# Router top-k selection in `choose`: the membership mask is reduced straight from the one-hot tensor, ahead of the fp32 `chosen` mask

A Trainium2 kernel in raw Bass, reviewed for correctness before it was run.

## The reference

~~~python
import jax, jax.numpy as jnp
from jax import lax
import numpy as np
D_MODEL = 1024
BATCH = 1
SEQ = 256
DEPTH = 1
DEC_BATCH = 8
DEC_SEQ = 4
PAST_LEN = 2048
PAGE_SIZE = 128
LRU_WIDTH = D_MODEL
LRU_HEADS = 16
LRU_HEAD_DIM = LRU_WIDTH // LRU_HEADS
CONV_WIDTH = 4
LRU_C = 8.0
POOL_WIDTH = D_MODEL
POOL_WINDOWS = (2, 4, 8, 16)
POOL_GROUPS = len(POOL_WINDOWS)
POOL_GROUP_DIM = POOL_WIDTH // POOL_GROUPS
POOL_BUF = max(POOL_WINDOWS) - 1
N_EXPERTS = 32
TOP_K = 4
D_EXPERT = D_MODEL
SWIGLU_LIMIT = 7.0
SWIGLU_ALPHA = 1.702
PLE_DIM = 256
EPS = 1e-6
IN_COLS = LRU_WIDTH + POOL_WIDTH + 2 * D_MODEL
kernel_name = "hybrid_rglru_pool_moe_decode_step"
def rmsnorm(x, g):
    xf = x.astype(jnp.float32)
    y = xf * lax.rsqrt(jnp.mean(xf * xf, axis=-1, keepdims=True) + EPS)
    return (y * g.astype(jnp.float32)).astype(x.dtype)
def causal_conv(xa, buf, w, b):
    L = xa.shape[1]
    ext = jnp.concatenate([buf.astype(xa.dtype), xa], axis=1)
    out = b
    for k in range(CONV_WIDTH):
        out = out + ext[:, k:k + L] * w[k]
    return out, ext[:, -(CONV_WIDTH - 1):]
def rg_lru(xc, h0, pos, w_ra, b_ra, w_rx, b_rx, lam):
    B, L, W = xc.shape
    xh = xc.reshape(B, L, LRU_HEADS, LRU_HEAD_DIM)
    r = jax.nn.sigmoid((jnp.einsum('blhi,hij->blhj', xh, w_ra).reshape(B, L, W) + b_ra).astype(jnp.float32))
    ig = jax.nn.sigmoid((jnp.einsum('blhi,hij->blhj', xh, w_rx).reshape(B, L, W) + b_rx).astype(jnp.float32))
    log_a = -LRU_C * r * jax.nn.softplus(-lam.astype(jnp.float32))
    a = jnp.exp(log_a)
    mult = jnp.where((pos == 0)[None, :, None], 1.0, jnp.sqrt(-jnp.expm1(2.0 * log_a)))
    bterm = mult * ig * xc.astype(jnp.float32)
    bterm = bterm.at[:, 0].add(a[:, 0] * h0.astype(jnp.float32))
    def combine(lhs, rhs):
        a1, b1 = lhs
        a2, b2 = rhs
        return a1 * a2, a2 * b1 + b2
    _, h = lax.associative_scan(combine, (a, bterm), axis=1)
    return h.astype(xc.dtype), h[:, -1]
def pool_mix(xb, buf, pos, pool_w, pool_scale):
    B, L, W = xb.shape
    ext = jnp.concatenate([buf.astype(xb.dtype), xb], axis=1)
    extf = ext.astype(jnp.float32)
    cs = jnp.concatenate([jnp.zeros((B, 1, W), jnp.float32), jnp.cumsum(extf, axis=1)], axis=1)
    xbf = xb.astype(jnp.float32)
    outs = []
    for g, win in enumerate(POOL_WINDOWS):
        sl = slice(g * POOL_GROUP_DIM, (g + 1) * POOL_GROUP_DIM)
        tot = cs[:, POOL_BUF + 1:POOL_BUF + 1 + L, sl] - cs[:, POOL_BUF + 1 - win:POOL_BUF + 1 - win + L, sl]
        count = jnp.minimum(win, pos + 1).astype(jnp.float32)
        mixed = (tot / count[None, :, None] - xbf[..., sl]).astype(xb.dtype)
        outs.append(jnp.einsum('bld,de->ble', mixed, pool_w[g]))
    y = jnp.concatenate(outs, axis=-1) * pool_scale
    return y, ext[:, -POOL_BUF:]
def moe(u, w_router, b_router, w_gate_up, b_gate_up, w_down, b_down):
    B, L, D = u.shape
    t = u.reshape(B * L, D)
    logits = (t @ w_router + b_router).astype(jnp.float32)
    vals, idx = lax.top_k(logits, TOP_K)
    wts = jax.nn.softmax(vals, axis=-1)
    comb = jnp.einsum('tk,tke->te', wts, jax.nn.one_hot(idx, N_EXPERTS, dtype=jnp.float32)).astype(u.dtype)
    out = jnp.zeros_like(t)
    for e in range(N_EXPERTS):
        gu = t @ w_gate_up[e] + b_gate_up[e]
        gate = jnp.minimum(gu[:, :D_EXPERT], SWIGLU_LIMIT)
        up = jnp.clip(gu[:, D_EXPERT:], -SWIGLU_LIMIT, SWIGLU_LIMIT)
        h = (up + 1.0) * (gate * jax.nn.sigmoid(SWIGLU_ALPHA * gate))
        out = out + comb[:, e:e + 1] * (h @ w_down[e] + b_down[e])
    return out.reshape(B, L, D)
def layer(x, p, h0, conv_buf, pool_buf, pos0, i, g_mix, w_in, conv_w, conv_b, w_rg_a, b_rg_a, w_rg_x, b_rg_x,
          lru_lambda, pool_w, pool_scale, w_proj_a, w_proj_b, w_out, g_moe, w_router, b_router,
          w_gate_up, b_gate_up, w_down, b_down, g_ple, w_ple_gate, w_ple, g_ple_post):
    L = x.shape[1]
    pos = pos0 + jnp.arange(L, dtype=jnp.int32)
    u = rmsnorm(x, g_mix[i])
    z = u @ w_in[i]
    xa = z[..., :LRU_WIDTH]
    xb = z[..., LRU_WIDTH:LRU_WIDTH + POOL_WIDTH]
    ga = z[..., LRU_WIDTH + POOL_WIDTH:LRU_WIDTH + POOL_WIDTH + D_MODEL]
    gb = z[..., LRU_WIDTH + POOL_WIDTH + D_MODEL:]
    xc, conv_new = causal_conv(xa, conv_buf, conv_w[i], conv_b[i])
    ya, h_last = rg_lru(xc, h0, pos, w_rg_a[i], b_rg_a[i], w_rg_x[i], b_rg_x[i], lru_lambda[i])
    yb, pool_new = pool_mix(xb, pool_buf, pos, pool_w[i], pool_scale[i])
    merged = jax.nn.sigmoid(ga) * (ya @ w_proj_a[i]) + jax.nn.sigmoid(gb) * (yb @ w_proj_b[i])
    x = x + merged @ w_out[i]
    x = x + moe(rmsnorm(x, g_moe[i]), w_router[i], b_router[i], w_gate_up[i], b_gate_up[i], w_down[i], b_down[i])
    ple = rmsnorm(p @ w_ple[i], g_ple_post[i]) * jax.nn.sigmoid(rmsnorm(x, g_ple[i]) @ w_ple_gate[i])
    x = x + ple
    return x, h_last, conv_new, pool_new
def setup_inputs(seed: int = 0) -> dict:
    key = jax.random.key(seed)
    ks = iter(jax.random.split(key, 40))
    f32 = jnp.float32
    def nrm(shape, scale):
        return jax.random.normal(next(ks), shape, f32) * scale
    def gain(shape):
        return 1.0 + nrm(shape, 0.05)
    u = jax.random.uniform(next(ks), (DEPTH, LRU_WIDTH), f32, 0.9, 0.999)
    s = u ** (1.0 / LRU_C)
    lam = jnp.log(s) - jnp.log1p(-s)
    return {
        "x_prompt": nrm((BATCH, SEQ, D_MODEL), 1.0),
        "x_sample": nrm((DEC_BATCH, DEC_SEQ, D_MODEL), 1.0),
        "p_prompt": nrm((DEPTH, BATCH, SEQ, PLE_DIM), 1.0),
        "p_sample": nrm((DEPTH, DEC_BATCH, DEC_SEQ, PLE_DIM), 1.0),
        "state_lru_h": nrm((DEPTH, DEC_BATCH, LRU_WIDTH), 0.5),
        "state_conv": nrm((DEPTH, DEC_BATCH, CONV_WIDTH - 1, LRU_WIDTH), 1.0),
        "state_pool": nrm((DEPTH, DEC_BATCH, POOL_BUF, POOL_WIDTH), 1.0),
        "g_mix": gain((DEPTH, D_MODEL)),
        "w_in": nrm((DEPTH, D_MODEL, IN_COLS), D_MODEL ** -0.5),
        "conv_w": nrm((DEPTH, CONV_WIDTH, LRU_WIDTH), CONV_WIDTH ** -0.5),
        "conv_b": nrm((DEPTH, LRU_WIDTH), 0.01),
        "w_rg_a": nrm((DEPTH, LRU_HEADS, LRU_HEAD_DIM, LRU_HEAD_DIM), LRU_HEAD_DIM ** -0.5),
        "b_rg_a": nrm((DEPTH, LRU_WIDTH), 0.01),
        "w_rg_x": nrm((DEPTH, LRU_HEADS, LRU_HEAD_DIM, LRU_HEAD_DIM), LRU_HEAD_DIM ** -0.5),
        "b_rg_x": nrm((DEPTH, LRU_WIDTH), 0.01),
        "lru_lambda": lam,
        "pool_w": nrm((DEPTH, POOL_GROUPS, POOL_GROUP_DIM, POOL_GROUP_DIM), POOL_GROUP_DIM ** -0.5),
        "pool_scale": gain((DEPTH, POOL_WIDTH)),
        "w_proj_a": nrm((DEPTH, LRU_WIDTH, D_MODEL), LRU_WIDTH ** -0.5),
        "w_proj_b": nrm((DEPTH, POOL_WIDTH, D_MODEL), POOL_WIDTH ** -0.5),
        "w_out": nrm((DEPTH, D_MODEL, D_MODEL), D_MODEL ** -0.5),
        "g_moe": gain((DEPTH, D_MODEL)),
        "w_router": nrm((DEPTH, D_MODEL, N_EXPERTS), D_MODEL ** -0.5),
        "b_router": nrm((DEPTH, N_EXPERTS), 0.01),
        "w_gate_up": nrm((DEPTH, N_EXPERTS, D_MODEL, 2 * D_EXPERT), D_MODEL ** -0.5),
        "b_gate_up": nrm((DEPTH, N_EXPERTS, 2 * D_EXPERT), 0.01),
        "w_down": nrm((DEPTH, N_EXPERTS, D_EXPERT, D_MODEL), D_EXPERT ** -0.5),
        "b_down": nrm((DEPTH, N_EXPERTS, D_MODEL), 0.01),
        "g_ple": gain((DEPTH, D_MODEL)),
        "w_ple_gate": nrm((DEPTH, D_MODEL, D_MODEL), D_MODEL ** -0.5),
        "w_ple": nrm((DEPTH, PLE_DIM, D_MODEL), PLE_DIM ** -0.5),
        "g_ple_post": gain((DEPTH, D_MODEL)),
        "g_final": gain((D_MODEL,)),
    }
def reference(x_prompt, x_sample, p_prompt, p_sample, state_lru_h, state_conv, state_pool,
              g_mix, w_in, conv_w, conv_b, w_rg_a, b_rg_a, w_rg_x, b_rg_x, lru_lambda,
              pool_w, pool_scale, w_proj_a, w_proj_b, w_out, g_moe, w_router, b_router,
              w_gate_up, b_gate_up, w_down, b_down, g_ple, w_ple_gate, w_ple, g_ple_post, g_final):
    bp = x_prompt.shape[0]
    xp, xs = x_prompt, x_sample
    hp_l, cp_l, pp_l, hs_l, cs_l, ps_l = [], [], [], [], [], []
    for i in range(DEPTH):
        h0p = jnp.zeros((bp, LRU_WIDTH), jnp.float32)
        cb0p = jnp.zeros((bp, CONV_WIDTH - 1, LRU_WIDTH), xp.dtype)
        pb0p = jnp.zeros((bp, POOL_BUF, POOL_WIDTH), xp.dtype)
        xp, hp, cp, pp = layer(xp, p_prompt[i], h0p, cb0p, pb0p, 0, i, g_mix, w_in, conv_w, conv_b,
                               w_rg_a, b_rg_a, w_rg_x, b_rg_x, lru_lambda, pool_w, pool_scale,
                               w_proj_a, w_proj_b, w_out, g_moe, w_router, b_router, w_gate_up,
                               b_gate_up, w_down, b_down, g_ple, w_ple_gate, w_ple, g_ple_post)
        xs, hs, cs, ps = layer(xs, p_sample[i], state_lru_h[i], state_conv[i], state_pool[i], PAST_LEN, i,
                               g_mix, w_in, conv_w, conv_b, w_rg_a, b_rg_a, w_rg_x, b_rg_x, lru_lambda,
                               pool_w, pool_scale, w_proj_a, w_proj_b, w_out, g_moe, w_router, b_router,
                               w_gate_up, b_gate_up, w_down, b_down, g_ple, w_ple_gate, w_ple, g_ple_post)
        hp_l.append(hp.astype(x_prompt.dtype))
        cp_l.append(cp.astype(x_prompt.dtype))
        pp_l.append(pp.astype(x_prompt.dtype))
        hs_l.append(hs.astype(state_lru_h.dtype))
        cs_l.append(cs.astype(state_conv.dtype))
        ps_l.append(ps.astype(state_pool.dtype))
    y_prompt = rmsnorm(xp, g_final)
    y_sample = rmsnorm(xs, g_final)
    h_prompt = jnp.stack(hp_l)
    conv_prompt = jnp.stack(cp_l)
    pool_prompt = jnp.stack(pp_l)
    h_sample = jnp.stack(hs_l)
    conv_sample = jnp.stack(cs_l)
    pool_sample = jnp.stack(ps_l)
    return (y_prompt, y_sample, h_prompt, conv_prompt, pool_prompt, h_sample, conv_sample, pool_sample)
_drawn_inputs = setup_inputs
def setup_inputs(seed=0):
    import zlib
    import numpy as np
    out = dict(_drawn_inputs(seed))
    spreads = {}
    factors = {'b_rg_a': 8.0,
     'b_rg_x': 6.342,
     'b_gate_up': 8.0,
     'b_down': 8.0,
     'g_ple': 6.972,
     'g_ple_post': 2.887}
    for name, (base, spread) in spreads.items():
        noise = np.random.default_rng([zlib.crc32(name.encode()), seed]).standard_normal(out[name].shape)
        drawn = base * np.exp(spread * noise) if base else spread * noise
        out[name] = __import__('jax').numpy.asarray(drawn.astype(out[name].dtype))
    for name, factor in factors.items():
        out[name] = (out[name] * factor).astype(out[name].dtype)
    return out
~~~

## The kernel before

This version passed the check below.

Parts that the change does not touch are left out, as marked.

~~~python
from contextlib import ExitStack
import concourse.bass as bass
from concourse import mybir
ALU = mybir.AluOpType
ACT = mybir.ActivationFunctionType
AX = mybir.AxisListType
F32 = mybir.dt.float32
BF16 = mybir.dt.bfloat16
I32 = mybir.dt.int32
U32 = mybir.dt.uint32
P = 128
D = 1024
KC = D // P
SEQ = 256
DB, DS = 8, 4
NTOK = SEQ + DB * DS
TT = 3
ROWS = [128, 128, 32]
TAIL = 48
CONV = 4
PB = 15
PG = 4
WIN = [2, 4, 8, 16]
HIST = DB * (PB + 1 + CONV - 1)
SQUARE = 32
HIST_PAD = P + SQUARE
PLE = 256
EPS = 1e-6
NE = 32
TOPK = 4
CAP = 64
PASSES = -(-NTOK // CAP)
NCH = NE * PASSES
LIMIT, ALPHA = 7.0, 1.702
XA_W = (CONV - 1) + SEQ + DB * (CONV - 1 + DS)
XC_W = XA_W - (CONV - 1)
XB_W = PB + SEQ + DB * (PB + DS)
SLOTS = 8
FRONT = [("in", 0, 0), ("in", 2, 1), ("in", 4, 2), ("in", 1, 3), ("in", 3, 4), ("in", 5, 5),
         ("in", 6, 0), ("in", 7, 1), ("b", 0, 2), ("b", 1, 3), ("a", 0, 4), ("a", 1, 5),
         ("out", 0, 0), ("out", 1, 1)]
MOE_SLOT = [6, 7, 2, 3, 4, 5, 0, 1]
CHUNK = {("gate", 0): (0, 3, 0), ("gate", 1): (0, 3, 1), ("hT", 1): (0, 3, 2),
         ("up", 0): (1, 3, 0), ("up", 1): (1, 3, 1), ("out", 1): (1, 3, 2),
         ("hT", 0): (2, 2, 0), ("out", 0): (2, 2, 1)}
B_S, B_Y = 3, [4, 5, 6, 7, 3]
B_X = [4, 5, 6, 7]
FIRST_INPUTS = [(("xg", q), b) for q, b in enumerate(B_X)]
PAIRS = NE // 2
QUADS = NE // 4
LATE_QUAD = 4
LAST = NE - 4
OPENING = 2
AHEAD = {8: 0, 9: 1, 18: 1, 27: 1, 36: 1}
EXTRAS = len(AHEAD)
FIRST_LOADS = [3, 2]
TILES = [2, 0, 1]
RAW_BLOCKS = 2
WARM = [8, 2, 1]
HALVES = [(0, 0), (0, 1), (1, 0), (1, 1), (2, 0)]
QUARTERS, QW = 4, D // 4
GATE_PARTS = [(0, 0, 512), (0, 512, 1024), (2, 0, 256), (1, 0, 512), (1, 512, 768), (1, 768, 1024)]
LAST_PARTS = 3
GATE_LOADS, SMALL_LOADS = 4, 3
GU_PIECES, PIECES = KC // 2, KC // 2 + 2
QUAD_PIECES = 4 * PIECES
STREAM = [(2 * j + s, q) for j in range(2) for qs in (range(GU_PIECES), range(GU_PIECES, PIECES))
          for s in range(2) for q in qs]
BIAS_PARTS = 3
BIAS_ROWS = BIAS_PARTS * NE
V_GMIX, V_CW, V_CB, V_BRA, V_BRX, V_LAM, V_PS, V_GMOE, V_GPLE = 0, 8, 40, 48, 56, 64, 72, 80, 88
NVEC = 96
def ring_turn(n):
    return n - sum(k < n for k in AHEAD)
def held_before(n):
    if n in AHEAD:
        return max((k for k in AHEAD if k < n and AHEAD[k] == AHEAD[n]), default=None)
    at = ring_turn(n) - SLOTS
    return next((k for k in range(n) if k not in AHEAD and ring_turn(k) == at), None)
# ... lines 80 to 157 left out
def hybrid_layer(nc, x_prompt, x_sample, p_prompt, p_sample, state_lru_h, state_conv, state_pool,
# ... lines 159 to 165 left out
    with ctx:
        def sb(name, shape, dt=F32):
            return ctx.enter_context(nc.sbuf_tensor(name, shape, dt))
        def sem(name):
            return ctx.enter_context(nc.semaphore(name))
        ps = ctx.enter_context(nc.psum_tensor("ps", [P, 8, 512], F32))
# ... lines 172 to 214 left out
        wts = sb("wts", [P, TT, 8])
        chosen = sb("chosen", [P, TT, NE])
        member = sb("member", [P, TT, NE], BF16)
        comb = sb("comb", [P, TT, NE])
        pick_d = sb("pick_d", [P, 2, CAP], BF16)
# ... lines 220 to 236 left out
        W = KC * NTOK
# ... lines 238 to 247 left out
        sample_rows = flat_x[:, 2 * D:2 * D + QW].rearrange("p (c k) -> p k c", k=2)
        onehot = flat_x[:, 2 * D + QW:2 * D + QW + 384].rearrange("p (t k e) -> p t k e", t=TT, k=TOPK)
        weighted = flat_x[:, 2 * D + QW + 384:3 * D].rearrange("p (t k e) -> p t k e", t=TT, k=TOPK)
        below = sb("below", [P, PASSES])
# ... lines 252 to 317 left out
        sel_ahead = sem("sel_ahead")
        member_ready = sem("member_ready")
        passes_ready = sem("passes_ready")
        sel_ready = sem("sel_ready")
# ... lines 322 to 444 left out
        FRONT_IN = {"in": w_in[0], "a": w_proj_a[0], "b": w_proj_b[0], "out": w_out[0]}
# ... lines 446 to 586 left out
        def _(pool):
# ... lines 588 to 629 left out
            pool.dma_start(g_post_row, g_ple_post[0:1, :]).then_inc(g_post_landed, 16)
            quads, at = divmod(max(AHEAD), QUAD_PIECES)
            i, q = STREAM[at]
            pool.wait_ge(piece_used_up[q], 4 * quads + i + 1)
# ... lines 634 to 662 left out
        def _(pe):
# ... lines 664 to 789 left out
            def router_logits(t):
                M = min(ROWS[t], 64)
# ... lines 792 to 827 left out
            def for_quarters(out, block):
                for q in range(QUARTERS):
                    mm = pe.matmul(out[own_quarter(q), :], block, member[0:32, TT - 1, :], start=True, stop=True)
                return mm
            def tile_ranks(b, t, seen):
                if t == TT - 1:
                    return for_quarters(ps[:, b, t * NE:t * NE + NE], before[0:32, 0:32])
                for q in seen:
                    pe.matmul(ps[:, b, t * NE:t * NE + NE], ones[:], member[:, q, :],
                              start=(q == seen[0]), stop=False)
                return pe.matmul(ps[:, b, t * NE:t * NE + NE], before[:], member[:, t, :], start=not seen, stop=True)
            pe.wait_ge(member_ready, 2)
            ranks = begin("rank_ahead")
            for_quarters(ps[:, ranks, TT * NE:TT * NE + NE], expert_col[0:32, 0:32])
# ... lines 842 to 866 left out
            for q in range(3):
                gather_tile(q, 0)
            pe.wait_ge(member_ready, 3)
            b = begin("rank")
            tile_ranks(b, 1, [2, 0])
            for t in range(TT):
                mm = pe.matmul(ps[:, b, TT * NE:TT * NE + NE], ones[:], member[:, t, :],
                               start=(t == 0), stop=(t == TT - 1))
            mm.then_inc(filled[b], 1)
# ... lines 876 to 1398 left out
        def _(dve):
            step = Chain(dve, dve_step)
            V = nc.vector
# ... lines 1402 to 1430 left out
            for c in range(KC):
                wait_read(dve, ("uT", c))
                V.tensor_tensor(uT[:, c, :], rawT[:, c, :], rstd_row, ALU.mult).then_inc(u_scaled, 1)
            for n in range(1, RAW_BLOCKS):
                scale_raw_block(n)
            V.memset(xb[:, :, 0:PB], 0.0).then_inc(pads_set, 1)
            b = wait_filled(dve, "vec1")
            V.tensor_copy(vec[:, V_CW:NVEC], ps[:, b, V_CW:NVEC]).then_inc(emptied[b], 1)
            wait_read(dve, "vec1")
            lm = vec[:, V_LAM:V_LAM + KC]
            L = [lam[:, k, :] for k in range(12)]
            step.link(V.tensor_scalar(L[0], lm, -1.0, None, ALU.mult))
            V.tensor_tensor(L[1], lm, L[0], ALU.max).then_inc(lam_abs, 1)
            step.link(V.tensor_scalar(L[3], L[0], 0.0, None, ALU.max))
            def turn_squares(dst, src, rows, at, ks):
                for j in range(P // SQUARE):
                    own = slice(SQUARE * j, SQUARE * j + SQUARE)
                    last = V.transpose(dst[own, ks, at:at + SQUARE],
                                       src[rows, :].rearrange("p (k c) -> p k c", k=KC)[:, ks, own])
                return last
            def turn_histories(ks):
                for q in range(P // SQUARE):
                    last = turn_squares(hist, raw_hist, slice(SQUARE * q, SQUARE * q + SQUARE), SQUARE * q, ks)
                last.then_inc(hist_turned, 1)
            def softplus_rest():
                dve.wait_ge(lam_exp, 1)
                step.link(V.tensor_scalar(L[4], L[2], 2.0, None, ALU.add))
                step.link(V.reciprocal(L[5], L[4]))
                step.link(V.tensor_tensor(L[8], L[2], L[5], ALU.mult))
                step.link(V.tensor_tensor(L[9], L[8], L[8], ALU.mult))
                step.link(V.tensor_scalar(L[10], L[9], 1.0 / 17, None, ALU.mult))
                for m in range(15, 1, -2):
                    step.link(V.scalar_tensor_tensor(out=L[10], in0=L[10], scalar=1.0 / m, in1=L[9], op0=ALU.add,
                                                     op1=ALU.mult))
                step.link(V.scalar_tensor_tensor(out=L[11], in0=L[10], scalar=1.0, in1=L[8], op0=ALU.add, op1=ALU.mult))
                step.link(V.scalar_tensor_tensor(out=L[11], in0=L[11], scalar=2.0, in1=L[3], op0=ALU.mult, op1=ALU.add))
                V.tensor_scalar(L[6], L[11], -8.0, None, ALU.mult)
                V.tensor_scalar(L[7], L[11], 8.0, None, ALU.mult).then_inc(lam_set, 1)
            dve.wait_ge(conv_landed, 16)
            turn_squares(hist, raw_conv, slice(0, SQUARE), P, slice(0, KC)).then_inc(conv_turned, 1)
            def conv(p):
                for i in range(2):
                    wait_read(dve, ("z", 2 * p + i))
                if p:
                    dve.wait_ge(ya_ready, p)
                before_ = [0, 0]
                for k in range(CONV):
                    for i in range(2):
                        c = 2 * p + i
                        src = xa[:, p % 2, i * XA_W + k:i * XA_W + k + XC_W]
                        w = vec[:, V_CW + k * KC + c:V_CW + k * KC + c + 1]
                        if k == 0:
                            ins = V.tensor_scalar(xc[:, i, :], src, w, vec[:, V_CB + c:V_CB + c + 1],
                                                  ALU.mult, ALU.add)
                        else:
                            step.need(before_[i])
                            ins = V.scalar_tensor_tensor(out=xc[:, i, :], in0=src, scalar=w, in1=xc[:, i, :],
                                                         op0=ALU.mult, op1=ALU.add)
                        if k == CONV - 1 and i == 1:
                            ins.then_inc(xc_ready, 1)
                        else:
                            before_[i] = step(ins)
            def pooling(g):
                for i in range(2):
                    wait_read(dve, ("z", 8 + 2 * g + i))
                src, dst, spare = xb, s1, s2
                for lev in range(g + 1):
                    sh = 1 << lev
                    lo = 2 * sh - 1
                    step.link(V.tensor_tensor(dst[:, :, lo:], src[:, :, lo:], src[:, :, lo - sh:XB_W - sh], ALU.add))
                    src, dst, spare = dst, (spare if lev == 0 else src), None
                w = WIN[g]
                head = src[:, :, PB:PB + w - 1]
                step.link(V.scalar_tensor_tensor(out=head, in0=head, scalar=float(w),
                                                 in1=inv_count[:, 0:w - 1].unsqueeze(1).to_broadcast([P, 2, w - 1]),
                                                 op0=ALU.mult, op1=ALU.mult))
                if g:
                    wait_filled(dve, ("pool", g - 1, 1))
                V.scalar_tensor_tensor(out=mixed[:, :, 0:SEQ], in0=src[:, :, PB:PB + SEQ], scalar=1.0 / w,
                                       in1=xb[:, :, PB:PB + SEQ], op0=ALU.mult, op1=ALU.subtract)
                for i in range(2):
                    own = [prompt_samples(t[:, i, :], PB)[1][:, :, PB:] for t in (src, xb)]
                    last = V.scalar_tensor_tensor(out=mixed[:, i, SEQ:].rearrange("p (b t) -> p b t", b=DB),
                                                  in0=own[0], scalar=1.0 / w, in1=own[1],
                                                  op0=ALU.mult, op1=ALU.subtract)
                last.then_inc(mixed_ready, 1)
            def lru(p):
                dve.wait_ge(decay_ready, p + 1)
                sq = xa[:, p % 2, 0:2 * XC_W]
                flat = [t.rearrange("p c w -> p (c w)") for t in (a_, r_, i_, xc)]
                step.link(V.tensor_tensor(sq, flat[0], flat[0], ALU.mult))
                V.scalar_tensor_tensor(out=sq, in0=sq, scalar=1.0, in1=flat[1], op0=ALU.add, op1=ALU.mult) \
                    .then_inc(square_ready, 1)
                for i in range(4):
                    wait_read(dve, ("gate", p, i))
                step(V.tensor_tensor(flat[2], flat[2], flat[3], ALU.mult))
                step(V.memset(a_[:, :, SEQ:].rearrange("p c (b w) -> p c b w", b=DB)[:, :, :, CONV - 2:CONV - 1], 0.0))
                dve.wait_ge(mult_ready, p + 1)
                step(V.memset(xa[:, p % 2, :].rearrange("p (c w) -> p c w", c=2)[:, :, 0:CONV - 1], 0.0))
                step.link(V.memset(r_[:, :, 0:1], 1.0))
                step.link(V.tensor_tensor(flat[2], flat[2], flat[1], ALU.mult))
                step.link(V.tensor_copy(i_[:, :, SEQ:].rearrange("p c (b w) -> p c b w", b=DB)[:, :, :, CONV - 2],
                                        hist_h[:, 2 * p:2 * p + 2, :]))
                for i in range(2):
                    last = V.tensor_tensor_scan(out=xc[:, i, :], data0=a_[:, i, :], data1=i_[:, i, :], initial=0.0,
                                                op0=ALU.mult, op1=ALU.add)
                last.then_inc(h_scanned, 1)
            for p in range(4):
                conv(p)
                if p == 0:
                    dve.wait_ge(hist_landed, 16 * 2)
                    turn_histories(slice(0, 2))
                    softplus_rest()
                pooling(p)
                if p == 0:
                    turn_histories(slice(2, KC))
                lru(p)
            dve.wait_ge(small_landed, 16 * SMALL_LOADS)
            V.tensor_tensor(wrouter[:], wrouter[:], vec[:, V_GMOE:V_GMOE + KC].unsqueeze(2).to_broadcast([P, KC, NE]),
                            ALU.mult).then_inc(router_scaled, 1)
            dve.wait_ge(mixed_ready, PG)
            for i in range(BIAS_PARTS):
                rows = slice(NE * i, NE * i + NE)
                V.tensor_copy(expert_col[rows, 0:NE], ident[rows, rows])
                V.tensor_copy(expert_col[rows, NE:NE + 1], ident[rows, NE * i:NE * i + 1])
            step.link(V.tensor_tensor(fold[:, 0:32], ident[:, 0:32], ident[:, 32:64], ALU.add))
            step.link(V.tensor_tensor(fold[:, 0:32], fold[:, 0:32], ident[:, 64:96], ALU.add))
            step.link(V.tensor_tensor(fold[:, 0:32], fold[:, 0:32], ident[:, 96:128], ALU.add))
            for q in range(1, QUARTERS):
                last = V.tensor_copy(fold[:, own_quarter(q)], fold[:, 0:32])
            last.then_inc(fold_set, 1)
            dve.wait_ge(ya_ready, PG)
            V.tensor_copy(h_tail[:], ya[:, :, SEQ - 1::DS]).then_inc(h_kept, 1)
            for c in range(KC):
                b = wait_filled(dve, ("b", c))
                wait_read(dve, ("z", 24 + c))
                V.tensor_tensor(gb[:, c, :], gb[:, c, :], ps[:, b, 0:NTOK], ALU.mult).then_inc(emptied[b], 1)
            for c in range(KC):
                b = wait_filled(dve, ("a", c))
                wait_read(dve, ("z", 16 + c))
                V.tensor_tensor(ga[:, c, :], ga[:, c, :], ps[:, b, 0:NTOK], ALU.mult).then_inc(emptied[b], 1)
                wait_read(dve, ("a", c))
                V.tensor_tensor(ga[:, c, :], ga[:, c, :], gb[:, c, :], ALU.add).then_inc(merged_ready, 1)
                if c in (1, 3):
                    i = (c + 1) // 2
                    rows = BIAS_ROWS - NE * i
                    dve.wait_ge(bias_cast, i)
                    V.tensor_tensor(bias[0:rows, :], bias[0:rows, :], bias_parts[0:rows, :], ALU.subtract) \
                        .then_inc(bias_rest, 1)
            dve.wait_ge(x_back, 16 * (2 + QUARTERS))
            def turned(bank, t, h, at):
                if t == TT - 1:
                    return V.tensor_tensor(x2T[:, :, tok(t)].rearrange("p (q j) s -> p q j s", j=2),
                                           ps[:, bank, 0:2 * P].rearrange("p (j q s) -> p q j s", j=2, q=QUARTERS),
                                           vec[:, at:at + KC].rearrange("p (q j) -> p q j", j=2).unsqueeze(3)
                                           .to_broadcast([P, QUARTERS, 2, 32]), ALU.mult)
                return V.tensor_tensor(x2T[:, 4 * h:4 * h + 4, tok(t)], ps[:, bank, :].rearrange("p (c t) -> p c t", c=4),
                                       vec[:, at + 4 * h:at + 4 * h + 4].unsqueeze(2).to_broadcast([P, 4, P]), ALU.mult)
            def quarter_mean(g, bank):
                return V.tensor_scalar(stat[:, g, 1, 2:3], ps[:, bank, 0:1], 1.0 / D, EPS, ALU.mult, ALU.add)
            def add_out(half, t):
                b = wait_filled(dve, ("out", half, t))
                own = tile_columns(t, half)
                x_half = x1[t][:, own]
                V.tensor_tensor(x_half, x_half, ps[:, b, 0:own.stop - own.start], ALU.add).then_inc(emptied[b], 1)
            def factor_of(t, at):
                dve.wait_ge(roots[1], at + 1)
                step.link(V.reciprocal(stat[:, 1, 3, t:t + 1], stat[:, 1, 2, t:t + 1]))
            def mean_of(t, at):
                if t == TT - 1:
                    b = wait_filled(dve, ("sum", 1))
                    quarter_mean(1, b).then_inc(emptied[b], 1)
                    return
                dve.wait_ge(squares[1], at + 1)
                mean(1, P, slice(t, t + 1))
            def choose(t, at):
                R = ROWS[t]
                b = turns["logits"][0]
                if at == TT - 1:
                    wait_filled(dve, "logits")
                else:
                    dve.wait_ge(logits_ready, at + 1)
                ins = V.scalar_tensor_tensor(out=logits[0:R, t, :], in0=ps[0:R, b, t * NE:t * NE + NE],
                                             scalar=stat[0:R, 1, 3, t:t + 1], in1=brouter[0:R, :],
                                             op0=ALU.mult, op1=ALU.add)
                if at == TT - 1:
                    ins.then_inc(emptied[b], 1)
                    wait_read(dve, "logits")
                else:
                    step.link(ins)
                step.link(V.max(top[0:R, t, :], logits[0:R, t, :]))
                step.link(V.max_index(topi[0:R, t, :], top[0:R, t, :], logits[0:R, t, :]))
                step.link(V.tensor_copy(topf[0:R, t, :], topi[0:R, t, :]))
                step.link(V.tensor_tensor(onehot[:, t, :, :], iota_cap[:, 0:NE].unsqueeze(1).to_broadcast([P, TOPK, NE]),
                                          topf[:, t, 0:TOPK].unsqueeze(2).to_broadcast([P, TOPK, NE]), ALU.is_equal))
                step.link(V.tensor_reduce(chosen[:, t, :], onehot[:, t, :, :].rearrange("p k e -> p e k"), AX.X,
                                          ALU.add))
                V.tensor_copy(member[:, t, :], chosen[:, t, :]).then_inc(member_ready, 1)
                V.tensor_scalar(wts[0:R, t, 6:7], top[0:R, t, 0:1], -1.0, None, ALU.mult).then_inc(top_ready, 1)
            def column(buf, t, n):
                return buf[:, t, n:n + 1] if isinstance(n, int) else buf[:, t, bass.ds(n, 1)]
            def select_tile(t, n):
                for i in range(2):
                    last = V.tensor_scalar(sel[t][:, CAP * i:CAP * i + CAP], iota_slot[:], column(slot, t, n + i),
                                           stat[:, 1, 3, t:t + 1], ALU.is_equal, ALU.mult)
                return last
            def slots_of(name, tiles):
                b = wait_filled(dve, name)
                return V.scalar_tensor_tensor(out=slot[:, tiles, 0:NE],
                                              in0=ps[:, b, 0:TT * NE].rearrange("p (t e) -> p t e", t=TT)[:, tiles, :],
                                              scalar=1.0, in1=chosen[:, tiles, :], op0=ALU.add, op1=ALU.mult)
            def pick_expert(dst, e, scaled=False):
                col = expert_col[0:BIAS_ROWS, bass.ds(e, 1)] if not isinstance(e, int) else expert_col[0:BIAS_ROWS, e:e + 1]
                if scaled:
                    return V.tensor_scalar(dst[0:BIAS_ROWS, :], col.to_broadcast([BIAS_ROWS, CAP]), 1.0, None, ALU.mult)
                return V.tensor_copy(dst[0:BIAS_ROWS, :], col.to_broadcast([BIAS_ROWS, CAP]))
            pick_expert(pick_gu[:, 0, :], 0).then_inc(pick_gu_ready, 1)
            add_out(0, 2)
            add_out(0, 0)
            mean_of(2, 0)
            factor_of(2, 0)
            add_out(1, 0)
            choose(2, 0)
            mean_of(0, 1)
            factor_of(0, 1)
            add_out(0, 1)
            choose(0, 1)
            dve.wait_ge(squares[1], 3)
            step.link(V.tensor_scalar(half_sums[:, 0:1], half_sums[:, 0:1], 1.0 / D, EPS, ALU.mult, ALU.add))
            b = wait_filled(dve, "rank_ahead")
            step.link(V.tensor_copy(chosen[:, TT - 1, :], ps[:, b, TT * NE:TT * NE + NE]))
            slots_of("rank_ahead", slice(0, TT, 2)).then_inc(emptied[turns["rank_ahead"][0]], 1)
            wait_read(dve, "rank_ahead")
            select_tile(2, 0)
            select_tile(0, 0).then_inc(sel_ahead, 1)
            add_out(1, 1)
            b = wait_filled(dve, ("xT", 1, 1))
            V.tensor_copy(xT_last[:, 4:8, :], ps[:, b, :].rearrange("p (c t) -> p c t", c=4)).then_inc(emptied[b], 1)
            dve.wait_ge(squares[1], 4)
            V.tensor_scalar(stat[:, 1, 1, 1:2], half_sums[:, 1:2], 1.0 / D, half_sums[:, 0:1], ALU.mult, ALU.add) \
                .then_inc(means[1], 1)
            factor_of(1, 2)
            choose(1, 2)
            dve.wait_ge(member_ready, TT)
            step.link(slots_of("rank", slice(1, 2)))
            select_tile(1, 0).then_inc(sel_ready, 1)
            b = turns["rank"][0]
            dve.wait_ge(gain_landed, 16)
            def take_inputs(q):
                b = wait_filled(dve, ("xg", q))
                own = slice(2 * q, 2 * q + 2)
                gains = gain_pairs[:, own].unsqueeze(2).unsqueeze(3).to_broadcast([P, 2, 2, CAP])
                V.tensor_tensor(xg[:, own, :, :], ps[:, b, 0:2 * P].rearrange("p (c i s) -> p c i s", c=2, i=2), gains,
                                ALU.mult).then_inc(emptied[b], 1)
            take_inputs(0)
            take_inputs(1)
            dve.wait_ge(wts_raw, TT)
            step.link(V.reciprocal(wts[:, :, 5:6], wts[:, :, 4:5]))
            step.link(V.tensor_tensor(wts[:, :, 0:TOPK], wts[:, :, 0:TOPK], wts[:, :, 5:6].to_broadcast([P, TT, TOPK]),
                                      ALU.mult))
            step.link(V.tensor_tensor(weighted, onehot, wts[:, :, 0:TOPK].unsqueeze(3)
                                      .to_broadcast([P, TT, TOPK, NE]), ALU.mult))
            V.tensor_reduce(comb[:], weighted.rearrange("p t k e -> p t e k"), AX.X, ALU.add).then_inc(comb_ready, 1)
            dve.wait_ge(comb_ready, 1)
            step(V.tensor_copy(slot[:, :, NCH:NCH + 4], slot[:, :, LAST:NE]))
            V.tensor_reduce(passes_f[0:1, 0:1], ps[0:1, b, TT * NE:TT * NE + NE], AX.X, ALU.max) \
                .then_inc(emptied[b], 1)
            wait_read(dve, "rank")
            for c in range(PASSES - 1, 0, -1):
                at = LAST + NE * (c - 1)
                first = NE - LAST if c == 1 else 0
                step.link(V.tensor_scalar(slot[:, :, at + first:at + NE], slot[:, :, first:NE], float(-CAP * c), None,
                                          ALU.add))
            step.link(V.tensor_scalar(slot[:, :, LAST:NE], slot[:, :, 0:NE - LAST], float(-CAP), None, ALU.add))
            take_inputs(2)
            take_inputs(3)
            step.link(V.tensor_scalar(below[0:1, :], iota_pass[0:1, :], passes_f[0:1, 0:1], None, ALU.is_lt))
            step.link(V.tensor_reduce(passes_f[0:1, 1:2], below[0:1, :], AX.X, ALU.add))
            step.link(V.tensor_reduce(passes_f[0:1, 2:3], below[0:1, 1:PASSES], AX.X, ALU.add))
            V.tensor_copy(passes_i[0:1, 0:2], passes_f[0:1, 1:3]).then_inc(passes_ready, 1)
            def gathered(m, late):
                for j, b in enumerate(B_X):
                    dve.wait_ge(filled[b], inputs_gathered(b, m, late))
                    own = slice(2 * j, 2 * j + 2)
                    gains = gain_pairs[:, own].unsqueeze(2).unsqueeze(3).to_broadcast([P, 2, 2, CAP])
                    V.tensor_tensor(xg[:, own, :, :], ps[:, b, 0:2 * P].rearrange("p (c i s) -> p c i s", c=2, i=2), gains,
                                    ALU.mult).then_inc(emptied[b], 1)
            def add_pair(m, late, final=False):
                for t, h in HALVES[-1:] + HALVES[:-1]:
                    bank = pair_bank(t, h)
                    dve.wait_ge(filled[bank], sums_before(bank, m, late, final) + 1)
                    own = tile_columns(t, h)
                    x_half = x2[t][:, own]
                    V.tensor_tensor(x_half, x_half, ps[:, bank, 0:own.stop - own.start], ALU.add) \
                        .then_inc(emptied[bank], 1)
            def scale_embedding():
                for h in (2, 0, 1):
                    wait_read(dve, ("spread", h))
                dve.wait_ge(roots[2], 1)
                step.link(V.reciprocal(stat[:, 2, 3, :], stat[:, 2, 2, :]))
                for t in range(TT):
                    n, gains = (D, g_post) if t < TT - 1 else (QW, g_post_q)
                    step(V.scalar_tensor_tensor(out=ple[:, t, 0:n], in0=ple[:, t, 0:n], scalar=stat[:, 2, 3, t:t + 1],
                                                in1=gains, op0=ALU.mult, op1=ALU.mult))
            def swiglu(m, s):
                b = chunk_filled(dve, "gate", m, s)
                V.tensor_scalar(gate, ps[:, b, :], LIMIT, None, ALU.min).then_inc(emptied[b], 1)
                b = chunk_filled(dve, "up", m, s)
                V.tensor_scalar(up, ps[:, b, :], LIMIT, -LIMIT, ALU.min, ALU.max).then_inc(emptied[b], 1)
                dve.wait_ge(sig_ready, m * 2 + (s + 1))
                V.tensor_tensor(gate, gate, sg, ALU.mult).then_inc(swish_ready, 1)
                dve.wait_ge(swish_ready, m * 2 + (s + 1))
                chunk_read(dve, "up", m, s)
                V.scalar_tensor_tensor(out=up, in0=up, scalar=1.0, in1=gate, op0=ALU.add, op1=ALU.mult) \
                    .then_inc(hidden_ready, 1)
            def quad(Q, e0, late, embeds=False, ends=False):
                for j in range(2):
                    m, n, e = Q * 2 + j, Q * 4 + 2 * j, e0 + 2 * j
                    first, final = isinstance(m, int) and m == 0, ends and j == 1
                    if not first:
                        chunk_filled(dve, "out", m - 1, 1)
                    pick_expert(pick_gu[:, 1, :], e + 1, scaled=True).then_inc(pick_gu_ready, 1)
                    for s in range(2):
                        pick_expert(pick_d[:, s, :], e + s, scaled=True).then_inc(pick_d_ready, 1)
                    if not final:
                        for t in TILES:
                            last = select_tile(t, n + 2)
                        last.then_inc(sel_ready, 1)
                    for q in range(2):
                        for t in range(TT):
                            last = V.tensor_scalar(sel_w[:, t, CAP * q:CAP * q + CAP], iota_slot[:],
                                                   column(slot, t, n + q), column(comb, t, e + q),
                                                   ALU.is_equal, ALU.mult)
                    last.then_inc(sel_w_ready, 1)
                    swiglu(m, 0)
                    if not final:
                        pick_expert(pick_gu[:, 0, :], e + 2).then_inc(pick_gu_ready, 1)
                    if not first:
                        if isinstance(m, int) and m == 1:
                            dve.wait_ge(x1_copied, 2)
                            dve.wait_ge(row_copied, 1)
                        if embeds and j == 1:
                            b = wait_filled(dve, ("sum", 2))
                            quarter_mean(2, b).then_inc(emptied[b], 1)
                            mean(2, P, slice(0, 2))
                        add_pair(m, 2 if embeds and j == 1 else late)
                    if embeds and j == 1:
                        scale_embedding()
                    swiglu(m, 1)
                    if not final:
                        gathered(m + 1, 1 + j if embeds else late)
            quad(0, 0, 0)
            dve.wait_ge(passes_ready, 1)
            more = dve.value_load(passes_i[0:1, 1:2], min_val=0, max_val=PASSES - 1)
            step.link(V.tensor_scalar(slot[:, :, bass.ds(more * NE + LAST, NE - LAST)], slot[:, :, NCH:NCH + 4], 0.0, None,
                                      ALU.add))
            with dve.Fori(1, LATE_QUAD) as Q:
                quad(Q, Q * 4, 0)
            quad(LATE_QUAD, LATE_QUAD * 4, 0, embeds=True)
            with dve.Fori(LATE_QUAD + 1, QUADS - 1) as Q:
                quad(Q, Q * 4, 2)
            with dve.If(more > 0):
                with dve.Fori(0, more) as c:
                    with dve.Fori(0, QUADS) as q4:
                        quad(c * QUADS + q4 + (QUADS - 1), q4 * 4, 2)
            quad(more * QUADS + (QUADS - 1), LAST, 2, ends=True)
            b = chunk_filled(dve, "out", more * PAIRS + (PAIRS - 1), 1)
            V.tensor_copy(o_pair[CAP:2 * CAP, 512:1024], ps[CAP:2 * CAP, b, :]).then_inc(emptied[b], 1)
            add_pair(more * PAIRS + PAIRS, 2, final=True)
            for t, h in HALVES[-1:] + HALVES[:-1]:
                b = wait_tail_filled(dve, ("x2T", t, h))
                turned(b, t, h, V_GPLE).then_inc(t_emptied[b], 1)
            dve.wait_ge(squares[3], TT)
            mean(3, P, slice(0, 2))
            b = wait_tail_filled(dve, ("sum", 3))
            quarter_mean(3, b).then_inc(t_emptied[b], 1)
            dve.wait_ge(roots[3], 1)
            V.reciprocal(stat[:, 3, 3, :], stat[:, 3, 2, :]).then_inc(x2_squared, 1)
            dve.wait_ge(g_last_landed, 16 * (1 + QUARTERS))
            def tile_factor(t):
                if t == 0:
                    dve.wait_ge(squares[4], 1)
                    mean(4, P, slice(0, 1))
                    dve.wait_ge(roots[4], 1)
                else:
                    b = wait_tail_filled(dve, ("sum", 4))
                    quarter_mean(4, b).then_inc(t_emptied[b], 1)
                    dve.wait_ge(roots[4], 2)
                return V.reciprocal(stat[:, 4, 3, t:t + 1], stat[:, 4, 2, t:t + 1])
            def add_square_sum(at, dst):
                dve.wait_ge(squares[4], 3 + at)
                rest = EPS if at == 0 else last_sums[:, at - 1:at]
                return V.tensor_scalar(dst, last_sums[:, at:at + 1], 1.0 / D, rest, ALU.mult, ALU.add)
# ... lines 1824 to 1846 left out
_INS = ["x_prompt", "x_sample", "p_prompt", "p_sample", "state_lru_h", "state_conv", "state_pool", "g_mix", "w_in",
# ... lines 1848 to 1850 left out
_OUTS = [(1, SEQ, D), (DB, DS, D), (1, 1, D), (1, 1, CONV - 1, D), (1, 1, PB, D),
         (1, DB, D), (1, DB, CONV - 1, D), (1, DB, PB, D)]
def kernel(**inputs):
# ... lines 1854 to 1859 left out
    for name in _INS:
        a = _np.ascontiguousarray(inputs[name])
        arrays[f"in_{name}"] = a
        args.append(nc.dram_tensor(f"in_{name}", a.shape, _mybir.dt.from_np(a.dtype), kind="ExternalInput").ap())
    for i, shape in enumerate(_OUTS):
        args.append(nc.dram_tensor(f"out_{i}", shape, F32, kind="ExternalOutput").ap())
# ... lines 1866 to 1869 left out
~~~

## The change

The rank matmuls on the tensor engine wait only for the bf16 `member` mask, which used to be a copy of `chosen` made after a linked reduction. The change reduces the one-hot tensor directly into `member` and signals `member_ready` at once, taking one reduction and one same-engine wait out of the path to the ranks. `max` serves for the bf16 result because the entries are 0 or 1. The fp32 `chosen` mask follows in the shadow of the tensor engine's work, stepped on the vector engine's chain.

~~~diff
--- before.py
+++ after.py
@@ -1622,11 +1622,11 @@
                 step.link(V.max_index(topi[0:R, t, :], top[0:R, t, :], logits[0:R, t, :]))
                 step.link(V.tensor_copy(topf[0:R, t, :], topi[0:R, t, :]))
                 step.link(V.tensor_tensor(onehot[:, t, :, :], iota_cap[:, 0:NE].unsqueeze(1).to_broadcast([P, TOPK, NE]),
                                           topf[:, t, 0:TOPK].unsqueeze(2).to_broadcast([P, TOPK, NE]), ALU.is_equal))
-                step.link(V.tensor_reduce(chosen[:, t, :], onehot[:, t, :, :].rearrange("p k e -> p e k"), AX.X,
-                                          ALU.add))
-                V.tensor_copy(member[:, t, :], chosen[:, t, :]).then_inc(member_ready, 1)
+                ranked = onehot[:, t, :, :].rearrange("p k e -> p e k")
+                V.tensor_reduce(member[:, t, :], ranked, AX.X, ALU.max).then_inc(member_ready, 1)
+                step(V.tensor_reduce(chosen[:, t, :], ranked, AX.X, ALU.add))
                 V.tensor_scalar(wts[0:R, t, 6:7], top[0:R, t, 0:1], -1.0, None, ALU.mult).then_inc(top_ready, 1)
             def column(buf, t, n):
                 return buf[:, t, n:n + 1] if isinstance(n, int) else buf[:, t, bass.ds(n, 1)]
             def select_tile(t, n):
~~~

## The check

The check is the build for the chip, then a run in the instruction-level simulator with its race detector on. The run must end, and the outputs must be finite and agree with the reference within bounds. The ways it can end:

A. it passes
B. a data race: two accesses to the same memory (SBUF, PSUM or DRAM) that nothing orders, a PSUM bank conflict among them
C. a semaphore race: a wait that different increments can meet, or an increment or clear that is not ordered with a wait and can change what the wait sees
D. deadlock or hang: instructions wait on each other for ever, whether the build finds the cycle, the simulator stops, or the run times out
E. NaN or inf turns up in an output or on the way
F. wrong values: finite, but they differ from the reference by more than the check allows
G. a read of memory that was never written or still holds another tile's data, or an access out of bounds
H. the build refuses the kernel: no space, an operand or instruction that the hardware rules do not allow, or a check of the builder such as low-precision accumulation
I. the chip stops the program with an error

## The review, before the run

**What the chain does.** `Chain` is not shown, but its use fixes its meaning. `step.link(ins)` increments `dve_step` and then waits for it, since dependent instructions follow it directly. `step(ins)` only increments and returns a number for `step.need`. In `conv`, two alternating columns are still held by `step.need(before_[i])`, although another vector instruction lies between writer and reader. So this program does not count program order on the vector engine as ordering for a read after write. The Trainium skill's VectorE page agrees that the drain between two instructions is no visibility fence. It measured one intervening instruction to be enough on silicon, but that is not a semaphore order.

**`member`, written by DVE and read by PE.** The new reduce reads `onehot` after a linked write and carries `then_inc(member_ready, 1)`. There is one increment per `choose`, three in all, in the order tile 2, 0, 1. PE waits for 2 before "rank_ahead" and for 3 before "rank". Counts and producer are right.

**`member` values.** The four top indices of a row differ, so `max` and `add` over k both give 0 or 1, exact in bf16. All 128 partitions are still written, so the matmuls over `member[:, q, :]` see no unwritten rows. An fp32 source with a bf16 output is a legal VectorE conversion. A low-precision check should object to `add`, not `max`, but its text is not shown, so a small chance of a refusal remains.

**`chosen`, tile 2.** It is written by the stepped reduce in `choose(2, 0)`. It is overwritten by `step.link(V.tensor_copy(chosen[:, TT - 1, :], ...))`. In between, `factor_of(0, 1)` and the links in `choose(0, 1)` wait for higher `dve_step` values, which include the reduce. Safe.

**`chosen`, tile 0.** It is written in `choose(0, 1)` and read by `slots_of("rank_ahead", slice(0, TT, 2))`. The link on `half_sums[:, 0:1]` and the link on the `chosen` copy both come before that read. Safe.

**`chosen`, tile 1: the least trusted place.** After `choose(1, 2)` the code runs:

- `step(V.tensor_reduce(chosen[:, t, :], ranked, AX.X, ALU.add))`, with no wait
- `V.tensor_scalar(wts[0:R, t, 6:7], ...)`, incrementing `top_ready`
- `dve.wait_ge(member_ready, TT)`
- `step.link(slots_of("rank", slice(1, 2)))`, which reads `chosen[:, 1, :]` as `in1`

The candidate waits before that read:

- `member_ready` reaching 3 proves that the `member` reduce finished. That reduce now precedes the `chosen` reduce, so it says nothing about the latter. Before the change, the signalling copy came after a linked `chosen`.
- `wait_filled(dve, "rank")` inside `slots_of` depends on PE, whose gate for this tile is `pe.wait_ge(member_ready, 3)`. It carries the same knowledge and no more.
- `top_ready` is incremented after the `chosen` reduce, but DVE waits on its apparent consequence, `wts_raw`, only after `take_inputs(1)`.
- The link around `slots_of` waits after that instruction has been issued.

So nothing orders the write of `chosen[:, 1, :]` before its read by the next dependent instruction. The accesses cover the same 128 partitions and 32 columns. The unwaited `dve_step` increment is a signal of that write which could have been used directly. A race detector that forces the waits seen elsewhere should report this pair. In practice the PE round trip probably makes the value correct, so a race report is likelier than wrong numbers.

**Other points.** `onehot` is read twice in `choose` and not rewritten for that tile; `weighted` occupies separate columns. The `dve_step` increment goes through the chain's own counter, so later links stay consistent. There is no new wait, so no deadlock. PSUM use is unchanged.

Chances: A 0.07, B 0.83, C 0.01, D 0.01, E 0.01, F 0.02, G 0.01, H 0.04, I 0.00.

Forecast: B.

## The result

The version failed with a data race.

~~~text
RaceCondition: Single-core race (core 0)
READ(chosen) without proper synchronization with prior op WRITE(chosen) which is DVE instruction #279, but this READ is only synchronized with DVE instructions through #278.
Prior Instruction I-6507 : DVE TensorReduce out=[dt.float32@chosen_set+32:[[96, 128], [1, 32]]] in=[dt.float32@x_tok_set+2432:[[3072, 128], [1, 32], [32, 4]]] op=AluOpType.add axis=AxisListType.X  update:S[dve_step]++1
Current Instruction I-6511 : DVE TensorScalarPtr wait:S[psum_filled3]>=8 out=[dt.float32@slot_set+164:[[492, 128], [1, 32]]] in=[dt.float32@ps_set+1568:[[4096, 128], [1, 32]], 1, dt.float32@chosen_set+32:[[96, 128], [1, 32]]] op0=AluOpType.add reverse0=False op1=AluOpType.mult reverse1=False apply_transpose=False is_tensor_scalar_addr=False is_scalar_tensor_tensor=True is_tensor_tensor_scan=False negate_second_output=False  update:S[dve_step]++1
~~~

## The repair

A later version passed the same check. Against the failing version:

~~~diff
--- before.py
+++ after.py
@@ -1619,19 +1619,19 @@
                 else:
                     step.link(ins)
                 step.link(V.max(top[0:R, t, :], logits[0:R, t, :]))
                 step.link(V.max_index(topi[0:R, t, :], top[0:R, t, :], logits[0:R, t, :]))
                 step.link(V.tensor_copy(topf[0:R, t, :], topi[0:R, t, :]))
                 step.link(V.tensor_tensor(onehot[:, t, :, :], iota_cap[:, 0:NE].unsqueeze(1).to_broadcast([P, TOPK, NE]),
                                           topf[:, t, 0:TOPK].unsqueeze(2).to_broadcast([P, TOPK, NE]), ALU.is_equal))
                 ranked = onehot[:, t, :, :].rearrange("p k e -> p e k")
                 V.tensor_reduce(member[:, t, :], ranked, AX.X, ALU.max).then_inc(member_ready, 1)
-                step(V.tensor_reduce(chosen[:, t, :], ranked, AX.X, ALU.add))
+                step.link(V.tensor_reduce(chosen[:, t, :], ranked, AX.X, ALU.add))
                 V.tensor_scalar(wts[0:R, t, 6:7], top[0:R, t, 0:1], -1.0, None, ALU.mult).then_inc(top_ready, 1)
             def column(buf, t, n):
                 return buf[:, t, n:n + 1] if isinstance(n, int) else buf[:, t, bass.ds(n, 1)]
             def select_tile(t, n):
                 for i in range(2):
                     last = V.tensor_scalar(sel[t][:, CAP * i:CAP * i + CAP], iota_slot[:], column(slot, t, n + i),
                                            stat[:, 1, 3, t:t + 1], ALU.is_equal, ALU.mult)
                 return last
             def slots_of(name, tiles):
~~~

## Why

**The fault.** The change replaced a linked reduction into `chosen`, and the copy of it into `member`, with two reductions. The first writes `member` and signals. The second is `step(V.tensor_reduce(chosen[:, t, :], ranked, AX.X, ALU.add))`, which increments `dve_step` and leaves the wait to someone else. For tile 1 nobody waits before the next reader.

The reader is `step.link(slots_of("rank", slice(1, 2)))`, whose `scalar_tensor_tensor` takes `chosen[:, tiles, :]` as `in1`.

**Reading the message.**

- `chosen` is `[P, TT, NE]`, a row of 96 elements, so `chosen_set+32` is tile 1.
- The writer's input `x_tok_set+2432` agrees: `onehot` starts at 2 * 1024 + 256 = 2304, and one tile takes 4 * 32 = 128.
- The reader's output `slot_set+164` is tile 1 of a 492-element row.
- Its PSUM operand `ps_set+1568` is 3 * 512 + 32: bank 3, tile 1's columns.

These are the reduction in `choose(1, 2)` and the `slots_of` after it.

**Order of events.** In the vector engine's code order: the `member` reduction, the `chosen` reduction, the `wts[0:R, t, 6:7]` instruction, `dve.wait_ge(member_ready, TT)`, the wait on the bank, then the reader.

`member_ready` at 3 proves the `member` reduction and what was ordered before it, not the `chosen` reduction behind it. The bank's wait, `psum_filled3>=8`, rests on tensor-engine work that for this tile began at `pe.wait_ge(member_ready, 3)`, so it proves no more. The reader is therefore synchronised up to the instruction in front of the `chosen` reduction. The message says so: the write is #279 and the read is ordered through #278. That #278 is the `member` reduction follows from the two being adjacent; the message does not name it.

The writer's `update:S[dve_step]++1` was the signal to wait for. The link around `slots_of` waits for the reader's own increment, which comes too late to protect the read.

**Why the earlier version held.** There the `chosen` reduction was itself inside `step.link`. The copy into `member` and its signal came after that wait, so every later `chosen` reader was covered.

**Tiles 2 and 0.** Both were also written under a bare `step`, but linked instructions stand before their readers. The links on `half_sums[:, 0:1]` and on the copy into `chosen[:, TT - 1, :]` precede the `rank_ahead` read. Tile 1 has no linked instruction in the gap.

**The repair.** The only changed line is `step.link(V.tensor_reduce(chosen[:, t, :], ranked, AX.X, ALU.add))`. The link waits for the write's completion before the engine reaches the reader. It supplies the missing order, so it is a cure and does not merely silence the checker. `member_ready` is still signalled by the instruction ahead of that wait, so the tensor engine still need not wait for the same tile's `chosen` reduction. The `member` reduction is unchanged and still comes first; `max` in place of `add` had no part in the fault.

**Not settled.** `Chain` is left out, so where exactly `link` puts its wait is not visible. The repair links all three tiles, so no passing run has a bare `step` for tiles 2 and 0. Linking only tile 1 looks sufficient from the code (not run). The runs do not show whether the failing version's values were wrong.

## On a chip

Probably harmless most of the time, but not guaranteed: a `wts` instruction and a wait on tensor-engine matmuls lie between the write and the read. The Trainium skill's VectorE page measured stale same-engine reads between consecutive instructions without a semaphore, and found one intervening vector instruction enough to remove them. It presents that as a measurement, not as an ordering rule, and nothing shown ran this version on a chip.

## The review in hindsight

The forecast was right, and the place it trusted least is the place the tool named. The deciding step was asking what each wait before the read actually proves: "`member_ready` reaching 3 proves that the `member` reduce finished. That reduce now precedes the `chosen` reduce, so it says nothing about the latter." It then followed the bank wait through the tensor engine to the same gate instead of accepting the round trip as ordering.

It also separated the tiles. It closed tiles 2 and 0 by naming the links that stand before their next accesses, which left tile 1 as the single open pair. Its reading of `step` against `step.link`, taken from `conv` because `Chain` is left out, fits the report: the writer increments `dve_step`, and the reader's line carries no wait on it. No real flaw shows.

## What to carry to other kernels

When a signal is moved to an earlier instruction, list every reader that relied on it or on the wait before it, and ask which writes the signal still proves finished. When a linked write becomes a plain increment, find for each later reader or overwriter, including those on the same engine, an explicit drain or a wait that cannot be met before that increment has arrived; do this for each call of a shared helper, since the surrounding links may cover some calls and not the last. A round trip through another engine says nothing about a write that none of the waits along it covers.
